# Attention scores moved from three-part bf16 to stacked float32r operands, with the projection filler steps spread again over scores and values

A Trainium2 kernel in Tile, reviewed for correctness before it was run.

## The reference

~~~python
import jax, jax.numpy as jnp
from jax import lax
import numpy as np
D_MODEL = 2048
BATCH = 1
SEQ = 1024
DEPTH = 1
PLE_DIM = 256
ATT_HEADS = 16
ATT_HD = 64
ATT_W = ATT_HEADS * ATT_HD
ROT_DIM = ATT_HD // 4
ROPE_THETA = 500000.0
DILATION_CFG = ((128, 1), (512, 4), (2048, 16))
HG_HEADS = 8
HG_DK = 128
HG_DV = 128
HG_W = HG_HEADS * HG_DV
HG_F = HG_HEADS * HG_DK
HG_CHUNK = 64
MIX_W = ATT_W + HG_W
SPLITS = (ATT_W, ATT_W, ATT_W, ATT_W,
          HG_F, HG_F, HG_F, HG_W, HG_W)
IN_W = sum(SPLITS)
SPLIT_IDX = [int(i) for i in np.cumsum(SPLITS)[:-1]]
EPS = 1e-6
NEG = -1e30
kernel_name = 'hybrid_dilated_attn_hgrn2_parallel_block'
def rmsnorm(x, g):
    xf = x.astype(jnp.float32)
    y = xf * lax.rsqrt(jnp.mean(xf * xf, axis=-1, keepdims=True) + EPS)
    return (y * g.astype(jnp.float32)).astype(x.dtype)
def rope_partial(x, pos):
    inv = jnp.power(ROPE_THETA, -jnp.arange(0, ROT_DIM, 2, dtype=jnp.float32) / ROT_DIM)
    ang = pos.astype(jnp.float32)[..., None] * inv
    c = jnp.cos(ang)[:, :, None, :]
    s = jnp.sin(ang)[:, :, None, :]
    x1 = x[..., :ROT_DIM // 2]
    x2 = x[..., ROT_DIM // 2:ROT_DIM]
    return jnp.concatenate([x1 * c - x2 * s, x2 * c + x1 * s, x[..., ROT_DIM:]], axis=-1)
def dilated_band_attention(q, k, v, window, dilation):
    B, S, H, E = q.shape
    half = (window // 2) // dilation
    blk = half
    L = S // dilation
    nb = -(-L // blk)
    Lp = nb * blk
    def strided(t):
        t = t.reshape(B, L, dilation, H, E).transpose(0, 2, 3, 1, 4)
        return jnp.pad(t, ((0, 0), (0, 0), (0, 0), (0, Lp - L), (0, 0)))
    def neighbours(t):
        tp = jnp.pad(t, ((0, 0), (0, 0), (0, 0), (blk, blk), (0, 0)))
        parts = [tp[:, :, :, j * blk:j * blk + Lp].reshape(B, dilation, H, nb, blk, E) for j in range(3)]
        return jnp.concatenate(parts, axis=4)
    qb = strided(q).reshape(B, dilation, H, nb, blk, E)
    kb = neighbours(strided(k))
    vb = neighbours(strided(v))
    qa = jnp.arange(nb)[:, None] * blk + jnp.arange(blk)[None, :]
    ka = jnp.arange(nb)[:, None] * blk - blk + jnp.arange(3 * blk)[None, :]
    rel = ka[:, None, :] - qa[:, :, None]
    valid = (jnp.abs(rel) <= half) & (ka[:, None, :] >= 0) & (ka[:, None, :] < L)
    s = jnp.einsum('bdhnqe,bdhnke->bdhnqk', qb, kb)
    s = jnp.where(valid, s, NEG)
    m = jnp.max(s, axis=-1, keepdims=True)
    pe = jnp.exp(s - m)
    den = jnp.sum(pe, axis=-1)
    o = jnp.einsum('bdhnqk,bdhnke->bdhnqe', pe, vb) / den[..., None]
    lse = m[..., 0] + jnp.log(den)
    o = o.reshape(B, dilation, H, Lp, E)[:, :, :, :L].transpose(0, 3, 1, 2, 4).reshape(B, S, H, E)
    lse = lse.reshape(B, dilation, H, Lp)[:, :, :, :L].transpose(0, 3, 1, 2).reshape(B, S, H)
    return o, lse
def hgrn2_chunk_scan(q, k, v, g):
    B, S, H, K = q.shape
    V = v.shape[-1]
    C = HG_CHUNK
    N = S // C
    def chunks(t):
        return t.reshape(B, N, C, H, t.shape[-1]).transpose(1, 0, 3, 2, 4)
    tri = jnp.tril(jnp.ones((C, C), dtype=bool))
    def step(state, inp):
        qc, kc, vc, gc = inp
        b = jnp.cumsum(gc, axis=2)
        diff = b[:, :, :, None, :] - b[:, :, None, :, :]
        decay = jnp.exp(jnp.where(tri[:, :, None], diff, -jnp.inf))
        att = jnp.einsum('bhtk,bhsk,bhtsk->bhts', qc, kc, decay)
        o = (jnp.einsum('bhts,bhsv->bhtv', att, vc)
             + jnp.einsum('bhtk,bhkv->bhtv', qc * jnp.exp(b), state))
        b_last = b[:, :, -1:, :]
        state = (jnp.exp(b_last[:, :, 0, :])[..., None] * state
                 + jnp.einsum('bhsk,bhsv->bhkv', kc * jnp.exp(b_last - b), vc))
        return state, o
    s0 = jnp.zeros((B, H, K, V), dtype=q.dtype)
    _, o = lax.scan(step, s0, (chunks(q), chunks(k), chunks(v), chunks(g)))
    return o.transpose(1, 0, 3, 2, 4).reshape(B, S, H, V)
def hgrn2_direction(qh, vh, f_logit, lb):
    f = lb + (1.0 - lb) * jax.nn.sigmoid(f_logit)
    return hgrn2_chunk_scan(qh, 1.0 - f, vh, jnp.log(f))
def hybrid_layer(h, p_l, pos, w_in, w_out, g_pre, g_post, g_hg, lb_f, lb_b, w_pg, w_pp, g_ple):
    B, S, _ = h.shape
    f32 = jnp.float32
    u = rmsnorm(h, g_pre)
    z = u @ w_in
    aq, ak, av, ag, hq, hf_f, hf_b, hv, hg = jnp.split(z, SPLIT_IDX, axis=-1)
    def heads(t, n):
        return t.reshape(B, S, n, -1).astype(f32)
    q = rope_partial(heads(aq, ATT_HEADS), pos) * (ATT_HD ** -0.5)
    k = rope_partial(heads(ak, ATT_HEADS), pos)
    v = heads(av, ATT_HEADS)
    res = [dilated_band_attention(q, k, v, w, d) for (w, d) in DILATION_CFG]
    outs = jnp.stack([r[0] for r in res])
    lses = jnp.stack([r[1] for r in res])
    alpha = jax.nn.softmax(lses, axis=0)
    o_att = jnp.einsum('gbsh,gbshe->bshe', alpha, outs).reshape(B, S, ATT_W)
    y_att = o_att * jax.nn.silu(ag.astype(f32))
    qh = jax.nn.silu(heads(hq, HG_HEADS))
    vh = heads(hv, HG_HEADS)
    o_fw = hgrn2_direction(qh, vh, heads(hf_f, HG_HEADS), lb_f)
    o_bw = jnp.flip(hgrn2_direction(jnp.flip(qh, 1), jnp.flip(vh, 1),
                                    jnp.flip(heads(hf_b, HG_HEADS), 1), lb_b), 1)
    o_hg = rmsnorm(o_fw + o_bw, g_hg).reshape(B, S, HG_W)
    y_hg = o_hg * jax.nn.silu(hg.astype(f32))
    y = jnp.concatenate([y_att, y_hg], axis=-1).astype(h.dtype) @ w_out
    h = h + rmsnorm(y, g_post)
    gate = jax.nn.sigmoid((h @ w_pg).astype(f32))
    e = (p_l @ w_pp).astype(f32)
    h = h + rmsnorm((gate * e).astype(h.dtype), g_ple)
    return h
def setup_inputs(seed: int = 0) -> dict:
    key = jax.random.key(seed)
    ks = jax.random.split(key, 16)
    nrm = jax.random.normal
    x = nrm(ks[0], (BATCH, SEQ, D_MODEL), jnp.float32)
    p = nrm(ks[1], (DEPTH, BATCH, SEQ, PLE_DIM), jnp.float32)
    positions = (jnp.arange(SEQ, dtype=jnp.int32)[None, :]
                 + jax.random.randint(ks[2], (BATCH, 1), 0, 1024, dtype=jnp.int32))
    w_in = nrm(ks[3], (DEPTH, D_MODEL, IN_W), jnp.float32) * D_MODEL ** -0.5
    w_out = nrm(ks[4], (DEPTH, MIX_W, D_MODEL), jnp.float32) * MIX_W ** -0.5
    g_pre = 1.0 + 0.05 * nrm(ks[5], (DEPTH, D_MODEL), jnp.float32)
    g_post = 1.0 + 0.05 * nrm(ks[6], (DEPTH, D_MODEL), jnp.float32)
    g_hg = 1.0 + 0.05 * nrm(ks[7], (DEPTH, HG_DV), jnp.float32)
    lb_fwd = 0.1 * nrm(ks[8], (DEPTH + 1, HG_F), jnp.float32)
    lb_bwd = 0.1 * nrm(ks[9], (DEPTH + 1, HG_F), jnp.float32)
    w_pg = nrm(ks[10], (DEPTH, D_MODEL, D_MODEL), jnp.float32) * D_MODEL ** -0.5
    w_pp = nrm(ks[11], (DEPTH, PLE_DIM, D_MODEL), jnp.float32) * PLE_DIM ** -0.5
    g_ple = 1.0 + 0.05 * nrm(ks[12], (DEPTH, D_MODEL), jnp.float32)
    return {'x': x, 'p': p, 'positions': positions, 'w_in': w_in, 'w_out': w_out,
            'g_pre': g_pre, 'g_post': g_post, 'g_hg': g_hg, 'lb_fwd': lb_fwd, 'lb_bwd': lb_bwd,
            'w_pg': w_pg, 'w_pp': w_pp, 'g_ple': g_ple}
def reference(x, p, positions, w_in, w_out, g_pre, g_post, g_hg, lb_fwd, lb_bwd, w_pg, w_pp, g_ple):
    lb_f_all = jnp.cumsum(jax.nn.softmax(lb_fwd.astype(jnp.float32), axis=0), axis=0)
    lb_b_all = jnp.cumsum(jax.nn.softmax(lb_bwd.astype(jnp.float32), axis=0), axis=0)
    h = x
    for i in range(DEPTH):
        h = hybrid_layer(h, p[i], positions, w_in[i], w_out[i], g_pre[i], g_post[i], g_hg[i],
                         lb_f_all[i].reshape(HG_HEADS, HG_DK), lb_b_all[i].reshape(HG_HEADS, HG_DK),
                         w_pg[i], w_pp[i], g_ple[i])
    return h
_drawn_inputs = setup_inputs
def setup_inputs(seed=0):
    import zlib
    import numpy as np
    out = dict(_drawn_inputs(seed))
    spreads = {}
    factors = {'lb_fwd': 8.0, 'lb_bwd': 8.0}
    for name, (base, spread) in spreads.items():
        noise = np.random.default_rng([zlib.crc32(name.encode()), seed]).standard_normal(out[name].shape)
        drawn = base * np.exp(spread * noise) if base else spread * noise
        out[name] = __import__('jax').numpy.asarray(drawn.astype(out[name].dtype))
    for name, factor in factors.items():
        out[name] = (out[name] * factor).astype(out[name].dtype)
    return out
~~~

## The kernel before

This version passed the check below.

Parts that the change does not touch are left out, as marked.

~~~python
import math
from contextlib import ExitStack, nullcontext
from itertools import islice
import numpy as np
import concourse.bass as bass
import concourse.tile as tile
from concourse import mybir
from concourse.masks import make_identity
from concourse._compat import with_exitstack
F32 = mybir.dt.float32
F32R = mybir.dt.float32r
BF16 = mybir.dt.bfloat16
I32 = mybir.dt.int32
AF = mybir.ActivationFunctionType
ALU = mybir.AluOpType
AX = mybir.AxisListType
PSUM = bass.MemoryType.PSUM
DRAM = bass.MemoryType.DRAM
S = 1024
D = 2048
INW = 9216
KT = 16
NEG = -1e30
EPS = 1e-6
PLE = 256
NGB = 4
PRIO = 3000
# ... lines 28 to 33 left out
class Kern:
    def __init__(self, tc, ctx):
# ... lines 36 to 39 left out
        self.cp = ctx.enter_context(tc.tile_pool(name="cp", bufs=1))
        self.wp = ctx.enter_context(tc.tile_pool(name="wp", bufs=3))
        self.ps = ctx.enter_context(tc.tile_pool(name="ps", bufs=1, space=PSUM))
        self.dr = ctx.enter_context(tc.tile_pool(name="dr", bufs=1, space=DRAM))
        self.ident = self.cp.tile([128, 128], F32, name="ident")
# ... lines 45 to 50 left out
    def gb(self):
        return self.ps.tile([128, 512], F32, name="gb", tag="gb", bufs=NGB)
    def wk(self, name, shape=(128, 512)):
        return self.ps.tile(list(shape), F32, name=name, tag="wk", bufs=8 - NGB)
    def piece(self, src, shape, dst=None, prio=True, sub=None):
        nc = self.nc
        with self.tc.high_priority(offset=PRIO) if prio else nullcontext():
            raw = self.wp.tile([128] + shape, F32, name="raw", tag="raw", bufs=3)
            nc.sync.dma_start(raw, src)
            if dst is None:
                wh = self.wp.tile([128] + shape, F32R, name="wh", tag="wh", bufs=3)
                wl = self.wp.tile([128] + shape, F32R, name="wl", tag="wl", bufs=3)
                wb = self.wp.tile([128] + shape, BF16, name="wb", tag="wb", bufs=3)
# ... lines 64 to 90 left out
    def rstd(self, ss, inv_n, tag):
        nc = self.nc
        n = ss.shape[1]
        m = self.sp.tile([128, n], F32, name=tag + "m")
        r = self.sp.tile([128, n], F32, name=tag + "r")
        t = self.sp.tile([128, n], F32, name=tag + "t")
# ... lines 97 to 104 left out
    def rstd2(self, ss, inv_n, tag):
        nc = self.nc
        V = nc.vector
        n = ss.shape[1]
        m = self.sp.tile([128, n], F32, name=tag + "m")
        r = self.sp.tile([128, n], F32, name=tag + "r")
        t = self.sp.tile([128, n], F32, name=tag + "t")
# ... lines 112 to 129 left out
    def prenorm(self, x, g_pre, pool, tiles):
        nc = self.nc
        for t in tiles:
            xt = pool.tile([128, D], F32, name="xt", tag="xt", bufs=5)
            nc.sync.dma_start(xt, x[128 * t:128 * t + 128, :])
            if t == 0:
                self.gpre = pool.tile([128, D], F32, name="gpre", tag="gpre", bufs=1)
                nc.sync.dma_start(self.gpre, g_pre[0:1, :].to_broadcast([128, D]))
            jk = pool.tile([128, D], BF16, name="xj", tag="xj", bufs=1)
            ss = self.sp.tile([128, 1], F32, name="xss")
# ... lines 140 to 149 left out
    def hg_consts(self, lbs, g_hg):
        nc = self.nc
        V = nc.vector
# ... lines 153 to 161 left out
        for B in (1, 2, 4, 8):
            a = cp.tile([128, 32], I32, name=f"hgm{B}")
# ... lines 164 to 168 left out
        self.hlo = cp.tile([128, 32], I32, name="hglo")
        V.tensor_scalar(self.hlo, x, 16, None, op0=ALU.is_lt)
        self.lb = cp.tile([128, 2, 8], F32, name="lb")
        self.omlb = cp.tile([128, 2, 8], F32, name="omlb")
        for d, src in enumerate(lbs):
            t = self.sp.tile([128, 2, 8], F32, name="lbt")
            nc.scalar.dma_start(t, src.rearrange("r (h p) -> p r h", p=128))
            m = self.sp.tile([128, 8], F32, name="lbm")
# ... lines 177 to 179 left out
            e = self.sp.tile([128, 2, 8], F32, name="lbe")
# ... lines 181 to 185 left out
        self.ghg = cp.tile([128, 1], F32, name="ghg")
        nc.scalar.dma_start(self.ghg, g_hg.rearrange("o p -> p o"))
    def h2i(self, name):
        return self.sp.tile([128, 32], I32, name=name, bufs=1)
    def h2(self, name):
        return self.big.tile([128, 512], F32, name=name, tag="h2", bufs=5)
    def gate_evac(self, dst, src):
        nc = self.nc
        sg = self.h2("sg")
        nc.scalar.activation(sg, src, AF.Sigmoid)
        nc.vector.tensor_tensor(dst, src, sg, op=ALU.mult)
    def hgrn(self, w_in, h, vsrc, yout):
        nc = self.nc
        V = nc.vector
        big = self.big
        ident = self.ident
        F2 = big.tile([128, 2, S], F32, name="F2", tag="F2", bufs=1)
        vt = big.tile([128, 8, 128], F32, name="hvt", tag="hvt", bufs=1)
# ... lines 204 to 214 left out
        q = big.tile([128, S], F32, name="hq", tag="hq", bufs=1)
        self.group(w_in, base, lambda hf, p: self.gate_evac(q[:, 512 * hf:512 * hf + 512], p))
        X = big.tile([128, S], F32, name="X", tag="X", bufs=2)
        O = big.tile([128, S], F32, name="O", tag="O", bufs=1)
        Q2 = big.tile([128, 2, S], F32, name="Q2", tag="Q2", bufs=1)
        KD = big.tile([128, S], F32, name="KD", tag="KD", bufs=1)
        TB = big.tile([128, 2032], F32, name="TB", tag="ht", bufs=1)
# ... lines 222 to 229 left out
        T = f2
        n = S
        toff = 0
        acc = big.tile([128, 8, 32], F32, name="hacc", tag="hacc", bufs=1)
        pa = [self.wk("pa", (128, 4, 128)) for _ in range(2)]
        def low(dst, lf, rf):
            for c in range(8):
                for r in range(4):
# ... lines 238 to 241 left out
        B = 1
        slot = 1
        TT = lambda o, i, t: V.tensor_tensor(o, i, t, op=ALU.mult)
        while B < 128:
# ... lines 246 to 273 left out
            Xn = big.tile([128, S], F32, name="X", tag="X", bufs=2)
# ... lines 275 to 290 left out
            X = Xn
# ... lines 292 to 297 left out
            T = tn
            n = nb
            B *= 2
        ATT = big.tile([128, 8, 128], F32, name="ATT", tag="KD", bufs=1)
# ... lines 302 to 306 left out
        def tr(src, name, tag, eng):
            dst = big.tile([128, 8, 128], F32, name=name, tag=tag, bufs=1)
# ... lines 309 to 317 left out
        ST = []
        for d in range(2):
            st = big.tile([128, 8, 128], F32, name="hst", tag="X", bufs=2)
# ... lines 321 to 334 left out
        gt = big.tile([128, S], F32, name="hgt", tag="gt", bufs=1)
        self.group(w_in, base + 4096, lambda hf, p: self.gate_evac(gt[:, 512 * hf:512 * hf + 512], p))
        ss = self.sp.tile([128, 8], F32, name="hss")
        po = []
        for hf in range(2):
            p = self.wk("pout", (128, 4, 128))
            po.append(p)
            for i in range(4):
                c = 4 * hf + i
                o = c * 128
                nc.tensor.matmul(p[:, i], ATT[:, c], vt[:, c], start=True, stop=False)
                if c > 0:
                    nc.tensor.matmul(p[:, i], Q2[:, 1, o:o + 128], ST[0][:, c - 1], start=False, stop=(c == 7))
                if c < 7:
                    nc.tensor.matmul(p[:, i], Q2[:, 0, o:o + 128], ST[1][:, c], start=False, stop=True)
            sq = self.h2("hsq")
            nc.scalar.activation(sq, p.rearrange("p a b -> p (a b)"), AF.Square)
            V.tensor_reduce(ss[:, 4 * hf:4 * hf + 4], sq.rearrange("p (a b) -> p a b", a=4), axis=AX.X, op=ALU.add)
        rs = self.rstd2(ss, 1.0 / 128, "h")
        ons = []
        for hf in range(2):
            on = self.h2("hon")
            ons.append(on)
            V.tensor_tensor(on.rearrange("p (a b) -> p a b", a=4), po[hf],
                                   rs[:, 4 * hf:4 * hf + 4, None].to_broadcast([128, 4, 128]), op=ALU.mult)
        def finish():
            for hf in range(2):
                p2 = self.wk("po2")
                for i in range(4):
                    nc.tensor.transpose(p2[:, 128 * i:128 * i + 128], ons[hf][:, 128 * i:128 * i + 128], ident)
                yt = self.h2("hyt")
                V.scalar_tensor_tensor(yt, p2, self.ghg, gt[:, 512 * hf:512 * hf + 512], op0=ALU.mult, op1=ALU.mult)
                nc.sync.dma_start(yout[:, 512 * hf:512 * hf + 512], yt)
        self.rest = finish
    def att_consts(self, positions):
        nc = self.nc
        V = nc.vector
# ... lines 372 to 374 left out
        def ts(name, src, s1, op0, s2=None, op1=None, dt=I32):
            t = sp.tile([128, 1], dt, name=name, bufs=1)
            V.tensor_scalar(t, src, s1, s2, op0=op0, **({} if op1 is None else {"op1": op1}))
            return t
        p_i = sp.tile([128, 1], I32, name="api", bufs=1)
        nc.gpsimd.iota(p_i, pattern=[[0, 1]], base=0, channel_multiplier=1)
        b = ts("ab", p_i, 31, ALU.bitwise_and)
        rho = ts("arho", p_i, 5, ALU.arith_shift_right)
        tl = ts("atl", b, 4, ALU.mult)
        V.tensor_tensor(tl, tl, rho, op=ALU.add)
        pf = sp.tile([128, 1], F32, name="apf", bufs=1)
        V.tensor_copy(pf, p_i)
        tf = sp.tile([128, 1], F32, name="atf", bufs=1)
        V.tensor_copy(tf, tl)
        MK = big.tile([128, 768], F32, name="amask")
        e = self.h2("ae").bitcast(I32)[:, :384]
        nc.gpsimd.iota(e, pattern=[[1, 384]], base=-128, channel_multiplier=0)
        d = self.h2("ad")[:, :384]
        V.tensor_scalar(d, e, pf, None, op0=ALU.subtract)
        V.tensor_copy(e, d)
        V.tensor_scalar(e, e, 3, None, op0=ALU.bitwise_and)
        c2 = self.h2("ac2")[:, :384]
        V.tensor_scalar(c2, e, 0, None, op0=ALU.is_equal)
        V.tensor_tensor(d, d, d, op=ALU.mult)
# ... lines 399 to 403 left out
        V.scalar_tensor_tensor(m, m, -math.log(2.0), d, op0=ALU.mult, op1=ALU.add)
        e2 = self.h2("ae2").bitcast(I32)[:, :384]
        nc.gpsimd.iota(e2.rearrange("p (r c) -> p r c", r=4), pattern=[[1, 4], [4, 96]], base=-128, channel_multiplier=0)
        m = MK[:, 384:]
        V.tensor_scalar(m, e2, tf, None, op0=ALU.subtract)
        V.tensor_tensor(m, m, m, op=ALU.mult)
        V.tensor_scalar(m, m, 64.0 * 64.0, None, op0=ALU.is_le)
# ... lines 411 to 414 left out
        inv = sp.tile([128, 1], F32, name="ainv", bufs=1)
        V.memset(inv, 0.0)
        for j, f in enumerate(inv_freq()):
            mm = ts("am", j8, j, ALU.is_equal, dt=F32)
            V.scalar_tensor_tensor(inv, mm, float(f), inv, op0=ALU.mult, op1=ALU.add)
# ... lines 420 to 424 left out
        self.RC = big.tile([128, S], F32, name="acos")
        self.RS = big.tile([128, S], F32, name="asin")
        MAG = 12582912.0
        for hf in range(2):
            sl = slice(512 * hf, 512 * hf + 512)
            a = self.h2("aang")
            n = self.h2("an")
            nh = self.h2("anh")
            pi = nh.bitcast(I32)
            nc.scalar.dma_start(pi, positions[0:1, sl].to_broadcast([128, 512]))
            V.tensor_copy(a, pi)
            V.tensor_scalar(a, a, inv, None, op0=ALU.mult)
            V.tensor_scalar(n, a, 1.0 / (2 * math.pi), MAG, op0=ALU.mult, op1=ALU.add)
            V.tensor_scalar(n, n, MAG, None, op0=ALU.subtract)
            V.tensor_scalar(nh, n, 1.0 / 2048, MAG, op0=ALU.mult, op1=ALU.add)
            V.tensor_scalar(nh, nh, MAG, 2048.0, op0=ALU.subtract, op1=ALU.mult)
            V.tensor_tensor(n, n, nh, op=ALU.subtract)
            rem = 2 * math.pi
            for i in range(4):
# ... lines 444 to 452 left out
            RC = self.RC[:, sl]
            RS = self.RS[:, sl]
# ... lines 455 to 463 left out
        self.part = [big.tile([128, 512], F32, name=f"apart{i}") for i in range(2)]
        for t in self.part:
            nc.gpsimd.memset(t, 0.0)
        self.npart = 0
    def rope_evac(self, is_q, hf, src, fin):
        nc = self.nc
        sl = slice(512 * hf, 512 * hf + 512)
        raw = self.h2("araw")
        sc = -0.125 if is_q else 1.0
        nc.scalar.activation(raw, src, AF.Copy, scale=sc)
        pt = self.part[self.npart % 2]
        self.npart += 1
        for o in (0, 64):
            nc.sync.dma_start(pt[o:o + 8, :], raw[o + 8:o + 16, :])
            nc.sync.dma_start(pt[o + 8:o + 16, :], raw[o:o + 8, :])
        pr = self.h2("apr")
        nc.gpsimd.tensor_tensor(pr, pt, self.RS[:, sl], op=ALU.mult)
        nc.vector.tensor_tensor(raw, raw, self.RC[:, sl], op=ALU.mult)
        fin(raw, pr)
    def after(self, inst, mark):
        self.tc.add_manual_dep(inst.ins, mark.ins.name, mybir.DependencyInfo(mybir.DependencyClass.NoSync, mybir.DependencyReason.DATA),
# ... lines 485 to 488 left out
    class Pair:
        def __init__(self, K, w_in, hp, vsrc, yout):
            self.K, self.w_in, self.hp, self.vsrc, self.yout = K, w_in, hp, vsrc, yout
            self.nat = (slice(0, 64), slice(64, 128))
            self.qn = {}
            self.sm = {}
            self.fac = {}
        def keys(self):
            K, nat = self.K, self.nat
            nc = K.nc
            V = nc.vector
            self.KS = [K.big.tile([128, 2, S], BF16, name=f"ak{i}", tag=t, bufs=n)
                       for i, (t, n) in enumerate((("X", 2), ("X", 2), ("O", 1)))]
            def sink(hf, p):
                def fin(a, b):
                    kn = K.h2("akn")
                    V.tensor_tensor(kn.rearrange("p (r c) -> p c r", r=4), a.rearrange("p (c r) -> p c r", r=4),
                                    b.rearrange("p (c r) -> p c r", r=4), op=ALU.add)
                    a = kn
                    for s in range(3):
                        for h in range(2):
                            n, m = nat[h], nat[1 - h]
                            ks = self.KS[s][:, h].rearrange("p (r c) -> p r c", r=4)[:, :, 128 * hf:128 * hf + 128]
                            kd = ks[n]
                            an = a[n].rearrange("p (r c) -> p r c", r=4)
                            if s < 2:
                                nc.scalar.copy(kd, an)
                                V.tensor_tensor(an, an, kd, op=ALU.subtract)
                                nc.sync.dma_start(ks[m], kd)
                                if s == 0:
                                    nc.sync.dma_start(self.KS[2][m, h].rearrange("p (r c) -> p r c", r=4)[:, :, 128 * hf:128 * hf + 128], kd)
                            else:
                                V.tensor_copy(kd, an)
                K.rope_evac(False, hf, p, fin)
            return K.group_parts(self.w_in, 1024 + 128 * self.hp, sink)
        def queries(self):
            K = self.K
            def sink(hf, p):
                def fin(a, b):
                    self.qn[hf] = K.h2("aq")
                    K.nc.vector.tensor_tensor(self.qn[hf].rearrange("p (r i b) -> p i b r", i=4, r=4),
                                              a.rearrange("p (i b r) -> p i b r", i=4, r=4),
                                              b.rearrange("p (i b r) -> p i b r", i=4, r=4), op=ALU.add)
                K.rope_evac(True, hf, p, fin)
            return K.group_parts(self.w_in, 128 * self.hp, sink)
        def q_half(self, hf):
            K, nat = self.K, self.nat
            nc = K.nc
            V = nc.vector
            q = self.qn[hf]
            QT = K.big.tile([128, 2, 2, 512], BF16, name="aqt", tag="hv", bufs=1)
            self.QT = QT
            for c in range(2):
                cs = slice(256 * c, 256 * c + 256)
                for h in range(2):
                    n = nat[h]
                    qd = QT[n, h, :, cs]
                    nc.scalar.copy(qd, q[n, None, cs].to_broadcast([64, 2, 256]))
                    V.tensor_tensor(q[n, cs], q[n, cs], QT[n, h, 0, cs], op=ALU.subtract)
                t = K.big.tile([128, 2, 256], BF16, name="aq23", tag="hacc", bufs=1)
                nc.scalar.copy(t[:, 0], q[:, cs])
                V.tensor_tensor(t[:, 1], q[:, cs], t[:, 0], op=ALU.subtract)
                for h in range(2):
                    nc.sync.dma_start(QT[nat[1 - h], h, :, cs], t[nat[h]])
        def loads(self):
            K, vsrc = self.K, self.vsrc
            nc = K.nc
            self.vn = K.big.tile([128, 8, 2, 128], F32, name="avn", tag="ht", bufs=1)
            self.vc = K.big.tile([128, 4, 2, 128], F32, name="avc", tag="hvt", bufs=1)
            for k in range(2):
                nc.sync.dma_start(self.vc[:, :, k], vsrc[512 * k:512 * k + 512, :].rearrange("(p r) e -> p r e", r=4))
            row = vsrc.ap[0][0]
            for i0, st, n in ((0, 7, 2), (1, 1, 6)):
                t0 = K.wstart(i0)
                step = (K.wstart(i0 + st) - t0) * row
                for r in range(4):
                    src = bass.AP(tensor=vsrc.tensor, offset=vsrc.offset + (t0 + r) * row, ap=[[4 * row, 64], [step, n], [1, 128]])
                    nc.sync.dma_start(self.vn[64 * (r % 2):64 * (r % 2) + 64, i0:i0 + st * (n - 1) + 1:st, r // 2], src)
            self.yt = K.big.tile([128, S], F32, name="ayt", tag="gt", bufs=1)
        def scores(self, hf, fill):
            K, KS, QT = self.K, self.KS, self.QT
            nc = K.nc
            V = nc.vector
            sm = [K.big.tile([128, 2, 4, 256], F32, name=f"asm{h}", tag=("F2", "Q2")[h], bufs=1) for h in range(2)]
            own = K.sp.tile([128, 2, 2, 2, 4], F32, name="aown", bufs=1)
            oth = K.sp.tile([128, 2, 2, 2, 4], F32, name="aoth", bufs=1)
            for u, (loc, i) in enumerate(((0, 0), (0, 1), (1, 0), (0, 2), (1, 1), (0, 3), (1, 2), (1, 3))):
                w0 = K.wstart(4 * hf + i)
                sc = K.wk("asc")
                if loc:
                    ql = K.big.tile([128, 4, 4, 32], BF16, name="aql", tag="aql", bufs=3)
                    src = QT.rearrange("p h s (r i b) -> p (h s) r i b", i=4, r=4)[:, :, :, i]
                    (nc.gpsimd.tensor_copy if i % 2 else nc.scalar.copy)(ql, src)
                for h in range(2):
                    for s, sq in ((0, 0), (1, 0), (2, 1)):
                        if loc:
                            st = ql[:, 2 * h + sq].rearrange("p r b -> p (r b)")
                            mv = KS[s][:, h].rearrange("p (r c) -> p r c", r=4)[:, :, w0 // 4:w0 // 4 + 64]
                        else:
                            st = QT[:, h, sq, 128 * i:128 * i + 128]
                            mv = KS[s][:, h, 256 * i:256 * i + 256]
                        nc.tensor.matmul(sc[:, 256 * h:256 * h + 256], st, mv, start=(h == 0 and s == 0),
                                         stop=(s == 2), skip_group_check=True)
                if loc:
                    ms = (w0 - 128 * (4 * hf + i)) // 4 + 32
                    mk = K.MK[:, 384:].rearrange("p (r c) -> p r c", r=4)[:, :, ms:ms + 64]
                else:
                    mk = K.MK[:, 128 - 128 * hf:384 - 128 * hf].rearrange("p (r c) -> p r c", r=4)
                for h in range(2):
                    d = sm[h][:, loc, i]
                    V.tensor_tensor_reduce(out=d.rearrange("p (r c) -> p r c", r=4),
                                           in0=sc[:, 256 * h:256 * h + 256].rearrange("p (r c) -> p r c", r=4), in1=mk, scale=1.0,
                                           scalar=3.0e38, op0=ALU.add, op1=ALU.min, accum_out=own[:, 0, loc, h, i:i + 1])
                    nc.scalar.activation(d, d, AF.Exp, scale=-1.0, bias=own[:, 0, loc, h, i:i + 1],
                                         accum_out=own[:, 1, loc, h, i:i + 1])
                if u % 2:
                    next(fill, None)
            for x in range(4):
                for y in range(4):
# ... lines 608 to 610 left out
            m = K.sp.tile([128, 2, 2, 4], F32, name="afm", bufs=1)
            e = K.sp.tile([128, 2, 2, 2, 4], F32, name="afe", bufs=1)
            for l in range(2):
                V.tensor_tensor(m[:, l], own[:, 0, l], oth[:, 0, 1 - l], op=ALU.min)
                V.tensor_tensor(e[:, 1, l], m[:, l], oth[:, 0, 1 - l], op=ALU.subtract)
            V.tensor_tensor(e[:, 0], m, own[:, 0], op=ALU.subtract)
            nc.scalar.activation(e, e, AF.Exp)
            V.tensor_tensor(own[:, 1], own[:, 1], e[:, 0], op=ALU.mult)
            for l in range(2):
                V.tensor_tensor(e[:, 1, l], e[:, 1, l], oth[:, 1, 1 - l], op=ALU.mult)
            V.tensor_tensor(m, own[:, 1], e[:, 1], op=ALU.add)
            V.reciprocal(m, m)
            V.tensor_tensor(m, m, e[:, 0], op=ALU.mult)
            self.sm[hf] = sm
            self.fac[hf] = m
        def values(self, hf):
            K, vn, vc, yt = self.K, self.vn, self.vc, self.yt
            nc = K.nc
            V = nc.vector
            sm, f = self.sm.pop(hf), self.fac.pop(hf)
            o = K.wk("ao")
            ov = o.rearrange("p (i r b) -> p i r b", i=4, r=4)
            steps = [(l, i) for i in range(4) for l in range(2)]
            pt = {}
            def turn(n):
                l, i = steps[n]
                p = K.wk("apt", (128, 2, 2, 128))
                for h in range(2):
# ... lines 639 to 643 left out
                    for c in range(2):
                        nc.tensor.transpose(p[:, h, c], d[:, 128 * c:128 * c + 128], K.ident)
                if n % 2 == 0:
                    pt[n // 2] = K.big.tile([128, 2, 2, 2, 128], F32, name="aPT", tag=("KD", "hq")[n // 2 % 2], bufs=1)
                (nc.scalar.copy if n % 2 else V.tensor_copy)(pt[n // 2][:, n % 2], p)
            def use(n):
                l, i = steps[n]
                P = pt[n // 2][:, n % 2]
                for c in range(2):
                    for h in range(2):
                        hs = slice(64 * h, 64 * h + 64)
                        if l:
                            nc.tensor.matmul(o[hs, 128 * i:128 * i + 128], vn[:, 4 * hf + i, c, hs], P[:, h, c],
                                             start=False, stop=(n == 7 and c == 1), skip_group_check=True)
                        else:
                            nc.tensor.matmul(ov[hs, :, i, :], vc[:, i, c, hs], P[:, h, c].rearrange("p (i b) -> p i b", i=4),
                                             start=(n == 0 and c == 0), stop=False, skip_group_check=True)
            for n in range(10):
                if n < 8:
                    turn(n)
                if n >= 2:
                    use(n - 2)
            nc.scalar.copy(yt[:, 512 * hf:512 * hf + 512].rearrange("p (i b r) -> p i r b", i=4, r=4), ov)
        def gate(self):
            K = self.K
            nc = K.nc
            def sink(hf, p):
                sl = slice(512 * hf, 512 * hf + 512)
                sg = K.h2("sg")
                nc.scalar.activation(sg, p, AF.Sigmoid)
                nc.vector.tensor_tensor(sg, p, sg, op=ALU.mult)
                nc.gpsimd.tensor_tensor(sg, sg, self.yt[:, sl], op=ALU.mult)
                nc.sync.dma_start(self.yout[:, sl], sg)
            return K.group_parts(self.w_in, 3072 + 128 * self.hp, sink)
@with_exitstack
def tile_hybrid(ctx, tc, x, p, positions, w_in, w_out, g_pre, g_post, g_hg, lb_fwd, lb_bwd, w_pg, w_pp, g_ple, out):
    nc = tc.nc
    K = Kern(tc, ctx)
# ... lines 682 to 688 left out
    yD = [K.dr.tile([128, S], F32, name=f"yD{i}") for i in range(16)]
    hD = K.dr.tile([4, 128, D], F32, name="hD")
    up = ctx.enter_context(tc.tile_pool(name="up", bufs=1))
    K.sp = ctx.enter_context(tc.tile_pool(name="sp", bufs=4))
    def halves(name):
        return ([up.tile([128, KT, 512], F32R, name=f"{name}h{i}", tag=f"h{i}") for i in range(2)],
                [up.tile([128, KT, 512], BF16, name=f"{name}l{i}", tag=f"l{i}") for i in range(2)])
    K.uh, K.ul = halves("u")
    V = nc.vector
    vD = [K.dr.tile([S, 512], F32, name=f"vD{i}") for i in range(4)]
    def v_group(cg, toks, pool):
        c0 = (2048, 2560, 7168, 7680)[cg]
        pb = {t: (K.gb() if t < NGB else K.wk("vb")) for t in toks}
        for k in range(KT):
            wh, wl, wb = K.piece(w_in[128 * k:128 * k + 128, c0:c0 + 512], [512], prio=False,
                                 sub=V if len(toks) == 2 and k % 2 else None)
            for t in toks:
                hi = K.uh[t // 4][:, k, 128 * (t % 4):128 * (t % 4) + 128]
                nc.tensor.matmul(pb[t], hi, wh, start=(k == 0), stop=False)
                nc.tensor.matmul(pb[t], hi, wl, start=False, stop=False)
            for t in toks:
                lo = K.ul[t // 4][:, k, 128 * (t % 4):128 * (t % 4) + 128]
                nc.tensor.matmul(pb[t], lo, wb, start=False, stop=(k == KT - 1))
        for t in toks:
            vo = pool.tile([128, 512], F32, name="vo", tag="vo", bufs=3)
            (nc.scalar.copy if t % 2 else V.tensor_copy)(vo, pb[t])
            nc.sync.dma_start(vD[cg][128 * t:128 * t + 128, :], vo)
    with tc.tile_pool(name="p0", bufs=1) as p0:
        warm = K.sp.tile([128, 1], F32, name="warm", bufs=1)
# ... lines 718 to 729 left out
    with tc.tile_pool(name="big", bufs=1) as big:
# ... lines 731 to 736 left out
        heads = [K.Pair(K, w_in, hp, vD[hp // 4][:, 128 * (hp % 4):128 * (hp % 4) + 128], yD[hp]) for hp in range(8)]
        def run(parts, n=8):
            for _ in range(n):
                next(parts, None)
        run(heads[0].queries(), 9)
        K.flush()
        run(heads[0].keys(), 9)
        heads[0].q_half(0)
        for n, a in enumerate(heads):
            b = heads[n + 1] if n < 7 else None
            a.loads()
            g = a.gate()
            if n == 0:
                run(g, 4)
            a.scores(0, g)
            bq = b.queries() if b else iter(())
            run(bq, 4)
            if n == 7:
                run(g, 2)
            a.q_half(1)
            a.values(0)
            a.scores(1, bq if b else islice(g, 2))
            run(bq)
            if b:
                run(b.keys(), 9)
                b.q_half(0)
            a.values(1)
            run(g)
    fin = ctx.enter_context(tc.tile_pool(name="fin", bufs=1))
    Y = [fin.tile([128, 4, D], F32, name=f"Y{i}", tag=f"Y{i}") for i in range(2)]
    yss = [fin.tile([128, 4, 4], F32, name=f"yss{i}") for i in range(2)]
    gss = [fin.tile([128, 4, 4], F32, name=f"gss{i}") for i in range(2)]
    korder = list(range(8, 16)) + list(range(8))
    def s2(name):
        return fin.tile([128, 512], F32, name=name, tag="s2", bufs=3)
    def g2(src, cs):
        t = fin.tile([128, 512], F32, name="g2", tag="g2", bufs=2)
        nc.sync.dma_start(t, src[0:1, cs].to_broadcast([128, 512]))
        return t
    def chunk(q):
        return slice(512 * q, 512 * q + 512)
    def half_tiles(name, hf):
        return (up.tile([128, KT, 512], F32R, name=f"{name}h{hf}", tag=f"h{hf}"),
                up.tile([128, KT, 512], BF16, name=f"{name}l{hf}", tag=f"l{hf}"))
    yT = [half_tiles("y", hf) for hf in range(2)]
    def y_load(hf, k):
        hi, lo = yT[hf]
        with tc.high_priority(offset=PRIO):
            raw = K.wp.tile([128, 512], F32, name="raw", tag="raw", bufs=3)
            nc.sync.dma_start(raw, yD[k][:, chunk(hf)])
            nc.scalar.copy(hi[:, k], raw)
            V.tensor_tensor(lo[:, k], raw, f32(hi[:, k]), op=ALU.subtract)
    def gemm(w, act, order, c0, sink, tail, bank, pre=None, get=None):
        toks = range(4)
# ... lines 791 to 794 left out
        def high(t, k, pc, first):
            a = hi[:, k, 128 * t:128 * t + 128]
            nc.tensor.matmul(pb[t], a, pc[0], start=first, stop=False)
            nc.tensor.matmul(pb[t], a, pc[1], start=False, stop=False)
        def low(t, k, pc, last):
            nc.tensor.matmul(pb[t], lo[:, k, 128 * t:128 * t + 128], pc[2], start=False, stop=last)
        for j, k in enumerate(order):
            if pre:
                pre(j, k)
# ... lines 804 to 809 left out
            else:
                pcs.append((k, pc))
        for t in toks:
            for i, (k, pc) in enumerate(pcs):
                high(t, k, pc, n == tail and i == 0)
            for i, (k, pc) in enumerate(pcs):
                low(t, k, pc, i == len(pcs) - 1)
            sink(t, pb[t])
    def junk_square(src, acc):
        jk = fin.tile([128, 512], BF16, name="jk", tag="jk", bufs=1)
        nc.scalar.activation(jk, src, AF.Square, accum_out=acc)
    def y_phase(hf, hook):
        for cg in range(4):
            def sink(t, p):
                dst = Y[hf][:, t, chunk(cg)]
                V.tensor_copy(dst, p)
                junk_square(dst, yss[hf][:, t, cg:cg + 1])
            gemm(w_out, yT[hf], korder, 512 * cg, sink, 1, K.gb, lambda j, k: hook(cg, j, k))
    def h_rstd(hf):
        ss = K.sp.tile([128, 4], F32, name="yst")
# ... lines 830 to 833 left out
    def h_unit(hf, u, r):
        mark = None
        new = None
        if u < 16:
            q, t = divmod(u, 4)
            cs = chunk(q)
            if t == 0:
                gpc[0] = g2(g_post, cs)
            yt = Y[hf][:, t, cs]
            xt = s2("xr")
            r0 = 512 * hf + 128 * t
            tc.keep_in_program_order(nc.sync.dma_start(xt, x2[r0:r0 + 128, cs]))
            V.scalar_tensor_tensor(yt, yt, r[:, t:t + 1], gpc[0], op0=ALU.mult, op1=ALU.mult)
            mark = nc.gpsimd.tensor_tensor(yt, yt, xt, op=ALU.add)
            if hf == 0:
                nc.scalar.dma_start(hD[t, :, cs], yt)
            new = (q, t, yt)
        if pend:
            q, t, yt = pend.pop()
            pp = K.wk("hp", (128, 4, 128))
            for k in range(4):
                tr = nc.tensor.transpose(pp[:, k], yt[:, 128 * k:128 * k + 128], K.ident)
                if k == 0 and mark is not None:
                    K.after(tr, mark)
            ts = slice(128 * t, 128 * t + 128)
            hi, lo = hT[hf]
            K.split_evac(hi[:, 4 * q:4 * q + 4, ts], lo[:, 4 * q:4 * q + 4, ts], pp)
        if new:
            pend.append(new)
    eT = {}
    def e_load(hf, dst):
        tc.keep_in_program_order(nc.sync.dma_start(dst, pin[512 * hf:512 * hf + 512, :].rearrange("(t p) c -> p t c", p=128)))
        eT[hf] = (dst, fin.tile([128, 2, 512], F32R, name="eh", tag="eh"), fin.tile([128, 2, 512], BF16, name="el", tag="el"))
    def e_unit(hf, t):
        src, eh, el = eT[hf]
        pp = K.wk("pp", (128, 2, 128))
        for k in range(2):
            nc.tensor.transpose(pp[:, k], src[:, t, 128 * k:128 * k + 128], K.ident)
        K.split_evac(eh[:, :, 128 * t:128 * t + 128], el[:, :, 128 * t:128 * t + 128], pp)
    def e_phase(hf, G, cg):
        def sink(t, p):
            (V.tensor_copy if t % 2 else nc.scalar.copy)(G[:, t, chunk(cg)], p)
        gemm(w_pp, eT[hf][1:], [0, 1], 512 * cg, sink, 1, lambda: K.wk("pe"))
    def g_phase(hf, G, hook, fin_t=None, get=None, tail=1):
        for cg in range(4):
            if cg < 2:
                e_phase(hf, G, 2 * cg)
                e_phase(hf, G, 2 * cg + 1)
            cs = chunk(cg)
            gq = g2(g_ple, cs)
            def sink(t, p):
                gt = G[:, t, cs]
                sg = s2("sg")
                a = nc.scalar.activation(sg, p, AF.Sigmoid)
                b = V.tensor_tensor(gt, sg, gt, op=ALU.mult)
                junk_square(gt, gss[hf][:, t, cg:cg + 1])
                nc.gpsimd.tensor_tensor(gt, gt, gq, op=ALU.mult)
                if cg == 3 and fin_t:
                    if t:
                        fin_t(t - 1, a, b)
# ... lines 894 to 897 left out
    YL = [*range(6, 47, 3), 46, 47]
# ... lines 899 to 908 left out
    def every3(f, ext={}, off=0):
        def hook(cg, j, k=None):
            n = 16 * cg + j
            if n % 3 == off and n // 3 < 17:
                f(n // 3)
            if n in ext:
                ext[n]()
        return hook
    def e_hooks(hf, dst, n0, n1):
        ext = {n1 + t: (lambda t=t: e_unit(hf, t)) for t in range(4)}
        ext[n0] = lambda: e_load(hf, dst)
# ... lines 920 to 926 left out
    gs = K.sp.tile([128, 4], F32, name="gst4")
    V.tensor_reduce(gs, gss[0], axis=AX.X, op=ALU.add)
    rg = K.rstd2(gs, 1.0 / D, "y")
    G1 = up.tile([128, 4, D], F32, name="G1", tag="h0")
# ... lines 931 to 939 left out
    wx = fin.tile([128, 2, 8, 512], F32R, name="wx", tag="Y0")
    wxb = up.tile([128, 8, 512], BF16, name="wxb", tag="l0")
    def getx(j):
        return (wx[:, 0, j - 8], wx[:, 1, j - 8], wxb[:, j - 8]) if j >= 8 else None
    def fin1(t, a=None, b=None):
        ss = K.sp.tile([128, 1], F32, name="gst")
# ... lines 946 to 962 left out
_INS = ['x', 'p', 'positions', 'w_in', 'w_out', 'g_pre', 'g_post', 'g_hg', 'lb_fwd', 'lb_bwd', 'w_pg', 'w_pp', 'g_ple']
_OUTS = [((1, 1024, 2048), 'float32')]
def kernel(**inputs):
# ... lines 966 to 972 left out
    for name in _INS:
        a = _np.ascontiguousarray(inputs[name])
        arrays[f"in_{name}_dram"] = a
        args.append(nc.dram_tensor(f"in_{name}_dram", a.shape, _mybir.dt.from_np(a.dtype), kind="ExternalInput").ap())
    for i, (shape, dtype) in enumerate(_OUTS):
        dt = _mybir.dt.from_np(_np.dtype(dtype))
        args.append(nc.dram_tensor(f"out_{i}_dram", shape, dt, kind="ExternalOutput").ap())
# ... lines 980 to 985 left out
~~~

## The change

The change replaces the three bf16 key images and the bf16 query images with a float32r high part and low part. Each head's two key parts are stacked on the two 64-partition halves, so two K=128 matmuls per head give all four products. The operands are rounded in `h2` scratch tiles and placed by DMA, which shortens the Vector and Scalar work. The gate and next-query projections are then interleaved more evenly, with two filler steps inside each `values` call to keep TensorE busy during the transposes.

~~~diff
--- before.py
+++ after.py
@@ -496,30 +496,22 @@
         def keys(self):
             K, nat = self.K, self.nat
             nc = K.nc
             V = nc.vector
-            self.KS = [K.big.tile([128, 2, S], BF16, name=f"ak{i}", tag=t, bufs=n)
-                       for i, (t, n) in enumerate((("X", 2), ("X", 2), ("O", 1)))]
+            self.KS = [K.big.tile([128, S], F32R, name=f"ak{h}", tag="X", bufs=2) for h in range(2)]
             def sink(hf, p):
                 def fin(a, b):
                     kn = K.h2("akn")
                     V.tensor_tensor(kn.rearrange("p (r c) -> p c r", r=4), a.rearrange("p (c r) -> p c r", r=4),
                                     b.rearrange("p (c r) -> p c r", r=4), op=ALU.add)
-                    a = kn
-                    for s in range(3):
-                        for h in range(2):
-                            n, m = nat[h], nat[1 - h]
-                            ks = self.KS[s][:, h].rearrange("p (r c) -> p r c", r=4)[:, :, 128 * hf:128 * hf + 128]
-                            kd = ks[n]
-                            an = a[n].rearrange("p (r c) -> p r c", r=4)
-                            if s < 2:
-                                nc.scalar.copy(kd, an)
-                                V.tensor_tensor(an, an, kd, op=ALU.subtract)
-                                nc.sync.dma_start(ks[m], kd)
-                                if s == 0:
-                                    nc.sync.dma_start(self.KS[2][m, h].rearrange("p (r c) -> p r c", r=4)[:, :, 128 * hf:128 * hf + 128], kd)
-                            else:
-                                V.tensor_copy(kd, an)
+                    kh = K.h2("akh")
+                    nc.scalar.copy(kh.bitcast(F32R), kn)
+                    V.tensor_tensor(kn.bitcast(F32R), kn, kh, op=ALU.subtract)
+                    for h in range(2):
+                        n, m = nat[h], nat[1 - h]
+                        dst = f32(self.KS[h]).rearrange("p (r c) -> p r c", r=4)[:, :, 128 * hf:128 * hf + 128]
+                        nc.sync.dma_start(dst[n], kh[n].rearrange("p (r c) -> p r c", r=4))
+                        nc.sync.dma_start(dst[m], kn[n].rearrange("p (r c) -> p r c", r=4))
                 K.rope_evac(False, hf, p, fin)
             return K.group_parts(self.w_in, 1024 + 128 * self.hp, sink)
         def queries(self):
             K = self.K
@@ -534,23 +526,17 @@
         def q_half(self, hf):
             K, nat = self.K, self.nat
             nc = K.nc
             V = nc.vector
-            q = self.qn[hf]
-            QT = K.big.tile([128, 2, 2, 512], BF16, name="aqt", tag="hv", bufs=1)
-            self.QT = QT
-            for c in range(2):
-                cs = slice(256 * c, 256 * c + 256)
+            q = self.qn.pop(hf)
+            self.QT = [K.big.tile([128, 2, 512], F32R, name=f"aqt{i}", tag=t, bufs=1) for i, t in enumerate(("hv", "O"))]
+            qh = K.h2("aqh")
+            nc.scalar.copy(qh.bitcast(F32R), q)
+            V.tensor_tensor(q.bitcast(F32R), q, qh, op=ALU.subtract)
+            for sq, src in ((0, qh), (1, q)):
                 for h in range(2):
-                    n = nat[h]
-                    qd = QT[n, h, :, cs]
-                    nc.scalar.copy(qd, q[n, None, cs].to_broadcast([64, 2, 256]))
-                    V.tensor_tensor(q[n, cs], q[n, cs], QT[n, h, 0, cs], op=ALU.subtract)
-                t = K.big.tile([128, 2, 256], BF16, name="aq23", tag="hacc", bufs=1)
-                nc.scalar.copy(t[:, 0], q[:, cs])
-                V.tensor_tensor(t[:, 1], q[:, cs], t[:, 0], op=ALU.subtract)
-                for h in range(2):
-                    nc.sync.dma_start(QT[nat[1 - h], h, :, cs], t[nat[h]])
+                    for o in range(2):
+                        nc.sync.dma_start(f32(self.QT[sq])[nat[o], h], src[nat[h]])
         def loads(self):
             K, vsrc = self.K, self.vsrc
             nc = K.nc
             self.vn = K.big.tile([128, 8, 2, 128], F32, name="avn", tag="ht", bufs=1)
@@ -575,21 +561,24 @@
             for u, (loc, i) in enumerate(((0, 0), (0, 1), (1, 0), (0, 2), (1, 1), (0, 3), (1, 2), (1, 3))):
                 w0 = K.wstart(4 * hf + i)
                 sc = K.wk("asc")
                 if loc:
-                    ql = K.big.tile([128, 4, 4, 32], BF16, name="aql", tag="aql", bufs=3)
-                    src = QT.rearrange("p h s (r i b) -> p (h s) r i b", i=4, r=4)[:, :, :, i]
-                    (nc.gpsimd.tensor_copy if i % 2 else nc.scalar.copy)(ql, src)
+                    ql = []
+                    for sq in range(2):
+                        tag, n = ("hacc", 1) if i % 2 and sq else ("aql", 3)
+                        ql.append(K.big.tile([128, 2, 4, 32], F32R, name="aql", tag=tag, bufs=n))
+                        src = f32(QT[sq]).rearrange("p h (r i b) -> p h r i b", i=4, r=4)[:, :, :, i]
+                        (nc.gpsimd.tensor_copy if sq else nc.scalar.copy)(ql[sq], src)
                 for h in range(2):
-                    for s, sq in ((0, 0), (1, 0), (2, 1)):
+                    for sq in range(2):
                         if loc:
-                            st = ql[:, 2 * h + sq].rearrange("p r b -> p (r b)")
-                            mv = KS[s][:, h].rearrange("p (r c) -> p r c", r=4)[:, :, w0 // 4:w0 // 4 + 64]
+                            st = ql[sq][:, h].rearrange("p r b -> p (r b)")
+                            mv = KS[h].rearrange("p (r c) -> p r c", r=4)[:, :, w0 // 4:w0 // 4 + 64]
                         else:
-                            st = QT[:, h, sq, 128 * i:128 * i + 128]
-                            mv = KS[s][:, h, 256 * i:256 * i + 256]
-                        nc.tensor.matmul(sc[:, 256 * h:256 * h + 256], st, mv, start=(h == 0 and s == 0),
-                                         stop=(s == 2), skip_group_check=True)
+                            st = QT[sq][:, h, 128 * i:128 * i + 128]
+                            mv = KS[h][:, 256 * i:256 * i + 256]
+                        nc.tensor.matmul(sc[:, 256 * h:256 * h + 256], st, mv, start=(h == 0 and sq == 0),
+                                         stop=(sq == 1), skip_group_check=True)
                 if loc:
                     ms = (w0 - 128 * (4 * hf + i)) // 4 + 32
                     mk = K.MK[:, 384:].rearrange("p (r c) -> p r c", r=4)[:, :, ms:ms + 64]
                 else:
@@ -622,9 +611,9 @@
             V.reciprocal(m, m)
             V.tensor_tensor(m, m, e[:, 0], op=ALU.mult)
             self.sm[hf] = sm
             self.fac[hf] = m
-        def values(self, hf):
+        def values(self, hf, fill):
             K, vn, vc, yt = self.K, self.vn, self.vc, self.yt
             nc = K.nc
             V = nc.vector
             sm, f = self.sm.pop(hf), self.fac.pop(hf)
@@ -660,8 +649,10 @@
                                              start=(n == 0 and c == 0), stop=False, skip_group_check=True)
             for n in range(10):
                 if n < 8:
                     turn(n)
+                if n in (1, 5):
+                    next(fill, None)
                 if n >= 2:
                     use(n - 2)
             nc.scalar.copy(yt[:, 512 * hf:512 * hf + 512].rearrange("p (i b r) -> p i r b", i=4, r=4), ov)
         def gate(self):
@@ -750,18 +741,18 @@
                 run(g, 4)
             a.scores(0, g)
             bq = b.queries() if b else iter(())
             run(bq, 4)
-            if n == 7:
-                run(g, 2)
             a.q_half(1)
-            a.values(0)
-            a.scores(1, bq if b else islice(g, 2))
+            a.values(0, bq if b else g)
+            a.scores(1, bq if b else islice(g, 1))
             run(bq)
             if b:
+                if n:
+                    run(g, 2)
                 run(b.keys(), 9)
                 b.q_half(0)
-            a.values(1)
+            a.values(1, islice(g, 2) if n else iter(()))
             run(g)
     fin = ctx.enter_context(tc.tile_pool(name="fin", bufs=1))
     Y = [fin.tile([128, 4, D], F32, name=f"Y{i}", tag=f"Y{i}") for i in range(2)]
     yss = [fin.tile([128, 4, 4], F32, name=f"yss{i}") for i in range(2)]
~~~

## The check

The check is the build for the chip, then a run in the instruction-level simulator with its race detector on. The run must end, and the outputs must be finite and agree with the reference within bounds. The ways it can end:

A. it passes
B. a data race: two accesses to the same memory (SBUF, PSUM or DRAM) that nothing orders, a PSUM bank conflict among them
C. a semaphore race: a wait that different increments can meet, or an increment or clear that is not ordered with a wait and can change what the wait sees
D. deadlock or hang: instructions wait on each other for ever, whether the build finds the cycle, the simulator stops, or the run times out
E. NaN or inf turns up in an output or on the way
F. wrong values: finite, but they differ from the reference by more than the check allows
G. a read of memory that was never written or still holds another tile's data, or an access out of bounds
H. the build refuses the kernel: no space, an operand or instruction that the hardware rules do not allow, or a check of the builder such as low-precision accumulation
I. the chip stops the program with an error

## The review, before the run

**Filler counts against the gate's sink (least trust).** `group_parts` is not shown, but the earlier version, which passed, fixes its length.
- Old pair 0 did `run(g, 4)` and then four fills in `scores(0, g)`. That is eight `next` calls before any part of `yt` was written. The gate sink reads `self.yt[:, sl]`, so eight calls do not reach it.
- `run(b.keys(), 9)` drops its generator after nine calls, yet both halves of `KS` must be complete. The ninth call therefore runs both sinks.

So the gate may receive at most eight calls before `values(1)` ends, because that function's last line writes `yt[:, 512:]`. The new counts are:
- n = 0: 4 + 4, then `iter(())` in `values(1)`, total 8. Safe.
- n = 1..6: 4 in `scores(0)`, 2 from `run(g, 2)`, 2 in `values(1)`, total 8. Safe.
- n = 7: 4 in `scores(0, g)`. `values(0, bq if b else g)` adds 2, making 6. `islice(g, 1)` in `scores(1)` adds 1, making 7. `a.values(1, islice(g, 2) if n else iter(()))` adds 2, making 9.

The ninth call falls at loop step 5 of `values(1)`, before `nc.scalar.copy(yt[:, 512 * hf:...], ov)` for hf = 1. Sink 0 is fine, since `values(0)` wrote that half. Sink 1 issues `nc.gpsimd.tensor_tensor(sg, sg, self.yt[:, sl], ...)` on columns 512..1023, which this `ayt` tile has not written.

Tile orders accesses by the order of the code, so it records a read and then a later write. Nothing makes the read wait for the value. `ayt` uses tag `gt` with `bufs=1`, so those bytes still belong to pair 6's `ayt`. The simulator refuses such a read. The old n = 7 path gave 4 + 2 + 2 = 8 and stayed inside the limit.

**Query fills.** `bq` gets 4 + 2 + 4 calls, so its sinks now run at u = 5 of `scores(1)`. They write `b.qn`, which belongs to another object, and `q_half(1)` has already consumed `a.qn[1]`. Safe.

**PSUM.** `g` and `bq` hold two `gb` banks each, four in all. `bq` ends before `keys` opens its two. The `wk` use is unchanged by the fills. In each score bank, `start` is set only for h = 0, sq = 0; head 1 lands on other columns whose bits are clear and overwrites. Safe.

**Slots.**
- `KS` takes both `X` slots, and `QT` takes `hv` and `O`. Each is 4 KiB per partition, as before.
- Each `ql` tile is 1 KiB, which fits `aql` and `hacc`.
- The old `QT` is last read in scores traced before the next `q_half`.
- In `keys`, two `aq`, `araw`, `apr` and `akn` fill the five `h2` slots. `akh` waits for `araw` or `apr`, which `akn`'s add frees. There is no cycle.

**Layout.** `dst[n]` takes the high part and `dst[m]` the low part of the same head. `QT[sq][:, h]` carries that head's query on both halves, so the products pair up correctly. The `(r c)` order matches on both sides of the DMA.

**Dtypes.** The DMAs write through `f32(...)`, so source and destination are both float32. That matters because HWDGE cannot cast, and the Trainium skill's DMA page says a float32r destination always casts. The moved bytes were already rounded by `kh.bitcast(F32R)` and the in-place subtraction. A builder rule about who may produce float32r operands is the remaining build risk.

**Numerics.** High plus low with all four products should match the old accuracy. Masks and softmax are untouched.

Chances: A 6%, B 1%, C 1%, D 3%, E 3%, F 5%, G 75%, H 5%, I 1%.

Forecast: G.

## The result

The version read memory that it had not written, or went out of bounds.

~~~text
RuntimeError: Attempt to read data for sbuf tensor ayt_18032 (id: 2163) accessed memory that's potentially conflicting with
  - ayt_17085 (line 553, id: 2052)
~~~

## The repair

A later version passed the same check. Against the failing version:

~~~diff
--- before.py
+++ after.py
@@ -745,19 +745,19 @@
             a.q_half(1)
             a.values(0, bq if b else g)
             a.scores(1, bq if b else islice(g, 1))
             run(bq)
             if b:
                 if n:
                     run(g, 2)
                 run(b.keys(), 9)
                 b.q_half(0)
-            a.values(1, islice(g, 2) if n else iter(()))
+            a.values(1, islice(g, 1 if n == 7 else 2) if n else iter(()))
             run(g)
     fin = ctx.enter_context(tc.tile_pool(name="fin", bufs=1))
     Y = [fin.tile([128, 4, D], F32, name=f"Y{i}", tag=f"Y{i}") for i in range(2)]
     yss = [fin.tile([128, 4, 4], F32, name=f"yss{i}") for i in range(2)]
     gss = [fin.tile([128, 4, 4], F32, name=f"gss{i}") for i in range(2)]
     korder = list(range(8, 16)) + list(range(8))
     def s2(name):
         return fin.tile([128, 512], F32, name=name, tag="s2", bufs=3)
     def g2(src, cs):
~~~

## Why

**The lines.** The gate's output stage reads the attention result: `nc.gpsimd.tensor_tensor(sg, sg, self.yt[:, sl], op=ALU.mult)`. The half with hf = 1 is written only by the last line of `values(1)`, `nc.scalar.copy(yt[:, 512 * hf:512 * hf + 512]...)`. That sink must therefore come after that copy in code order. Nothing enforces this except the number of `next` calls made on the generator `g`.

**The limit.** `group_parts` is left out, but its use bounds it. In the version that passed, pair 0 ran `run(g, 4)` and then four fills in `scores(0, g)`, at u = 1, 3, 5 and 7. That is eight calls before any part of `yt` was written, so eight calls do not reach a sink. `run(b.keys(), 9)` makes nine calls and drops its generator, yet both halves of `KS` are used afterwards. The ninth call therefore runs the sinks.

**The count for n = 7, where `b` is None.**
- `a.scores(0, g)`: 4 calls.
- `a.values(0, bq if b else g)`: 2 calls, at steps 1 and 5, total 6.
- `a.scores(1, bq if b else islice(g, 1))`: 1 call, total 7.
- `a.values(1, islice(g, 2) if n else iter(()))`: call 8 at step 1 and call 9 at step 5.

The ninth call runs inside the loop of `values(1)`, before its closing copy. The hf = 0 half is safe, because `values(0)` wrote it. The hf = 1 sink reads columns 512 to 1023, which no earlier line had written for this pair.

For the other pairs the total before `values(1)` ends is eight: 4 + 4 for n = 0, and 4 + 2 + 2 for n = 1 to 6.

**From there to the message.** `ayt` has tag `gt` and `bufs=1`, so each pair's tile takes over the slot of the pair before. Pair 7's tile gets the slot at its first write, the copy in `values(0)`, which covers columns 0 to 511. The other half still holds the previous pair's result. The read then goes out under the new tile's name over bytes that the older tile wrote, so the message has `ayt_18032` conflicting with `ayt_17085`. No dependency could hold the read back, because in code order the write comes later.

**The repair.** The only changed line is `a.values(1, islice(g, 1 if n == 7 else 2) if n else iter(()))`. For n = 7 the total becomes 4 + 2 + 1 + 1 = 8. The fill at step 5 finds the slice exhausted, and `next(fill, None)` does nothing. The sinks then run in the `run(g)` that follows `a.values(1, ...)`, after the copy. This is a cure: the read now follows its write in code order, so Tile orders them. The other pairs keep their counts.

The float32r operands, the stacked keys and queries, the `ql` tiles, the slots and the remaining fills are the same in the failing and the passing version. The float32r operands, the stacked keys and queries and the `ql` tiles had no part in the fault.

**Not settled.** The message names neither the reading instruction nor the columns. That it is the gate's multiply on the hf = 1 half follows from the count and from the repair. What `group_parts` does inside each call is not shown.

## On a chip

Yes, it would do harm, by the code and not by a run: the gate would multiply the second half of pair 7 by whatever is in the `gt` slot, which by the code is pair 6's attention output, since the copy that would replace it is issued after the read and Tile makes a write wait for an earlier read of the same bytes. It would then store the product to `yD[7]` as finite but wrong values. Nothing shown says that the chip would object to such a read.

## The review in hindsight

The review named both the cause and the letter. Two steps decided it. The first was taking the length of the unseen generator from the version that passed: "That is eight `next` calls before any part of `yt` was written", together with the nine calls after which `keys()` is dropped. The second was adding the calls up separately for n = 0, 1 to 6 and 7, which gave 8, 8 and 9.

It also placed the ninth call at "loop step 5 of `values(1)`", before the copy for hf = 1. It kept the hf = 0 half apart as already written, and it named pair 6's `ayt` as the owner of the bytes. The tool's message agrees, since it names two `ayt` tiles.

It chose G over a race for the right reason: code order put the read before the write, so Tile orders the two by making the write wait for the read, and has no dependency that makes the read wait for the write. The places it closed as safe (slots, PSUM banks, layout, numerics) were unchanged in the version that passed.

## What to carry to other kernels

When generator steps are spread over other phases as filler, add up the calls for every kind of trip, the first and last included, and compare the sum with the step at which the generator reads another phase's result. An earlier passing version can fix that step even where the generator's body is not shown. Tile orders a read after a write only if the code issues the write first. A read issued too early from a tile in a reused slot can get the former tile's bytes.
